# A change to a kernel

A Trainium2 kernel in raw Bass. Each change is traced through the code before it is run; then its result is given, and at the end why.

## The inputs

From the reference program:

~~~python
D_MODEL = 1024
BATCH = 1
SEQ = 512
DEPTH = 2
N_MIXERS = 3
D_FF = 2816
LN_EPS = 1e-5
ALPHA = (2 * DEPTH) ** 0.25
BETA = (8 * DEPTH) ** -0.25
GRID_W = 64
NA_HEADS = 16
NA_HEAD_DIM = D_MODEL // NA_HEADS
NA_ROWS = 8
NA_COLS = 16
NA_QB = 16
HGRN_HEAD_DIM = 128
HGRN_HEADS = D_MODEL // HGRN_HEAD_DIM
HGRN_CHUNK = 64
S5_GROUP_CH = 16
S5_STATE = 64
S5_GROUPS = D_MODEL // S5_GROUP_CH
S5_GROUP_BLOCK = 16
N_NA_LAYERS = (DEPTH + N_MIXERS - 1) // N_MIXERS
N_HGRN_LAYERS = (DEPTH + N_MIXERS - 2) // N_MIXERS
N_S5_LAYERS = (DEPTH + N_MIXERS - 3) // N_MIXERS
kernel_name = 'hybrid_na_hgrn2_s5_macaron_deepnorm_encoder'
_drawn_inputs = setup_inputs
def setup_inputs(seed: int = 0) -> dict:
    key = jax.random.key(seed)
    ks = jax.random.split(key, 24)
    d = D_MODEL
    def nrm(k, shape, s):
        return jax.random.normal(k, shape, jnp.float32) * s
    s5_shape = (N_S5_LAYERS, 2, S5_GROUPS, S5_STATE)
    n_idx = jnp.arange(S5_STATE, dtype=jnp.float32)
    return {
        'x': nrm(ks[0], (BATCH, SEQ, d), 1.0),
        'c': nrm(ks[1], (BATCH, d), 1.0),
        'ada_w': nrm(ks[2], (DEPTH, d, 9 * d), d ** -0.5),
        'ada_b': nrm(ks[3], (DEPTH, 9 * d), 0.01),
        'ln_g': 1.0 + nrm(ks[4], (DEPTH, 3, d), 0.01),
        'ln_b': nrm(ks[5], (DEPTH, 3, d), 0.01),
        'ffn_w_in': nrm(ks[6], (DEPTH, 2, d, 2 * D_FF), d ** -0.5),
        'ffn_w_out': nrm(ks[7], (DEPTH, 2, D_FF, d), BETA * D_FF ** -0.5),
        'na_w_qkv': nrm(ks[8], (N_NA_LAYERS, d, 3 * d), d ** -0.5),
        'na_rpb': nrm(ks[9], (N_NA_LAYERS, NA_HEADS, 2 * NA_ROWS - 1, 2 * NA_COLS - 1), 0.1),
        'na_w_out': nrm(ks[10], (N_NA_LAYERS, d, d), BETA * d ** -0.5),
        'hgrn_w_in': nrm(ks[11], (N_HGRN_LAYERS, d, 5 * d), d ** -0.5),
        'hgrn_lb_logits': nrm(ks[12], (2, DEPTH, d), 0.1),
        'hgrn_norm_g': 1.0 + nrm(ks[13], (N_HGRN_LAYERS, d), 0.01),
        'hgrn_w_out': nrm(ks[14], (N_HGRN_LAYERS, d, d), BETA * d ** -0.5),
        's5_a_re': -0.5 + nrm(ks[15], s5_shape, 0.01),
        's5_a_im': math.pi * n_idx + nrm(ks[16], s5_shape, 0.01),
        's5_log_dt': jax.random.uniform(ks[17], (N_S5_LAYERS, 2, S5_GROUPS), jnp.float32, math.log(1e-3), math.log(1e-1)),
        's5_b_re': nrm(ks[18], (N_S5_LAYERS, S5_GROUPS, S5_STATE, S5_GROUP_CH), (2 * S5_GROUP_CH) ** -0.5),
        's5_b_im': nrm(ks[19], (N_S5_LAYERS, S5_GROUPS, S5_STATE, S5_GROUP_CH), (2 * S5_GROUP_CH) ** -0.5),
        's5_c_re': nrm(ks[20], (N_S5_LAYERS, S5_GROUPS, S5_GROUP_CH, S5_STATE), S5_STATE ** -0.5),
        's5_c_im': nrm(ks[21], (N_S5_LAYERS, S5_GROUPS, S5_GROUP_CH, S5_STATE), S5_STATE ** -0.5),
        's5_d': nrm(ks[22], (N_S5_LAYERS, d), 1.0),
        's5_w_out': nrm(ks[23], (N_S5_LAYERS, d, 2 * d), BETA * d ** -0.5),
    }
def setup_inputs(seed=0):
    import zlib
    import numpy as np
    out = dict(_drawn_inputs(seed))
    spreads = {}
    factors = {'ada_b': 7.337, 'na_rpb': 8.0, 'hgrn_lb_logits': 8.0, 'hgrn_norm_g': 8.0}
    for name, (base, spread) in spreads.items():
        noise = np.random.default_rng([zlib.crc32(name.encode()), seed]).standard_normal(out[name].shape)
        drawn = base * np.exp(spread * noise) if base else spread * noise
        out[name] = jnp.asarray(drawn.astype(out[name].dtype))
    for name, factor in factors.items():
        out[name] = (out[name] * factor).astype(out[name].dtype)
    return out
~~~

## The kernel

This version passes the check below. Parts that the changes do not touch are left out, as marked.

~~~python
from contextlib import ExitStack
import concourse.bass as bass
from concourse import mybir
class Phase:
    def __init__(self, kind, iters, body, kt, ffn=None, layer=None, sub=None, half=None, tile0=0, mixer=None, last=False,
                 per_tile=1, ln=None):
        self.kind, self.iters, self.body, self.kt = kind, iters, body, kt
        self.ffn, self.layer, self.sub, self.half, self.tile0 = ffn, layer, sub, half, tile0
        self.mixer, self.last, self.per_tile, self.ln = mixer, last, per_tile, ln
        self.ada = None
class AdaRide:
    def __init__(self, n, ride0, layer, half0, start=0):
        self.n, self.ride0, self.layer, self.half0, self.start = n, ride0, layer, half0, start
P = 128
# ... lines 15 to 21 left out
T = 512
D = 1024
KT = D // P
# ... lines 25 to 32 left out
NA_HEADS = 16
HD = D // NA_HEADS
# ... lines 35 to 37 left out
KEYS = ROWS * KW
KEY_START = [0, 8, 24, 32]
VARIANT = [0, 1, 1, 2]
SHIFT = [16, 8, 0]
# ... lines 42 to 51 stand in the diff
class Semaphores:
    def __init__(self, sem):
        self.w_hi_done = sem("w_hi_done")
        self.w_lo_done = sem("w_lo_done")
        self.unit_done = sem("unit_done")
# ... lines 57 to 80 left out
        self.h_ready = sem("h_ready")
        self.x_ready = sem("x_ready")
        self.const_done = sem("const_done")
# ... lines 84 to 124 left out
        self.ev_done = sem("ev_done")
        self.qs_done = sem("qs_done")
        self.gs_done = sem("gs_done")
        self.vtok_mm = sem("vtok_mm")
        self.vtok_ready = sem("vtok_ready")
        self.f_done = sem("f_done")
        self.k1_done = sem("k1_done")
        self.lg_done = sem("lg_done")
        self.cum_done = sem("cum_done")
        self.dd_done = sem("dd_done")
        self.e1_done = sem("e1_done")
        self.e2_done = sem("e2_done")
        self.gs1_done = sem("gs1_done")
        self.gs2_done = sem("gs2_done")
        self.gam_done = sem("gam_done")
        self.qq_done = sem("qq_done")
        self.kk_done = sem("kk_done")
        self.qg_done = sem("qg_done")
        self.a_mm = sem("a_mm")
        self.am_ready = sem("am_ready")
        self.kkt_mm = sem("kkt_mm")
        self.kkt_ready = sem("kkt_ready")
        self.pp_mm = sem("pp_mm")
        self.st_done = sem("st_done")
        self.inter_mm = sem("inter_mm")
        self.osq_done = sem("osq_done")
        self.ms_mm = sem("ms_mm")
        self.lnv_done = sem("lnv_done")
        self.hrstd_done = sem("hrstd_done")
        self.n1_done = sem("n1_done")
        self.n2_done = sem("n2_done")
        self.hhi_done = sem("hhi_done")
        self.ho_ready = sem("ho_ready")
        self.hconst = sem("hconst")
        self.am_zero = sem("am_zero")
# ... lines 160 to 169 left out
        for half, pairs in enumerate(HALF_PAIRS):
# ... lines 171 to 179 left out
    half, ride = [4, 0], 0
# ... lines 181 to 185 left out
    unit = pair = otile = stat = 0
    uses, last_user = [0] * 5, [None] * 5
    for n, ph in enumerate(phases):
        ph.n = n
        ph.u0, ph.p0, ph.y0, ph.t0 = unit, pair, otile, stat
        ph.uses, ph.last_user = list(uses), list(last_user)
# ... lines 192 to 203 left out
def build(nc, x_in, c_in, ada_w, ada_b, ln_g, ln_b, ffn_w_in, ffn_w_out, na_w_qkv, na_rpb, na_w_out,
# ... lines 205 to 207 left out
    with ctx:
        def sb(name, shape, dt=F32, where=ctx):
            return where.enter_context(nc.sbuf_tensor(name, shape, dt))
        sb("lead", [P, 96])
        x = sb("x", [P, KT, T])
        h_hi = sb("h_hi", [P, KT, T], F32R)
        h_lo = sb("h_lo", [P, KT, T], F32R)
# ... lines 215 to 218 left out
        sq = sb("sq", [P, T])
        zsum = sb("zsum", [P, T])
        qsum = sb("qsum", [P, T])
        mean = sb("mean", [P, T])
        tok = sb("tok", [P, 4, T // P])
        h32 = [sb(f"h32_{i}", [P, T]) for i in range(2)]
        ident = sb("ident", [P, P])
        mean_w = sb("mean_w", [P, P])
        head_w = sb("head_w", [P, P])
        one = sb("one", [P, 1])
        eps_col = sb("eps_col", [P, 1])
        vec = sb("vec", [P, 3, P])
        c_silu = sb("c_silu", [P, KT])
        mods = sb("mods", [P, LAYERS, MODS, KT])
        A = sb("A", [P, NLN, KT])
        B = sb("B", [P, NLN, KT])
        M = sb("M", [P, NLN, KT])
        AG = sb("AG", [P, NLN, KT])
        AB = sb("AB", [P, NLN, KT])
        lb = sb("lb", [P, 2, KT])
        lb1 = sb("lb1", [P, 2, KT])
        small = sb("small", [P, 4, 2 * KT])
        sb("gap", [P, 120])
        reg = ExitStack()
# ... lines 243 to 246 left out
        reg = ExitStack()
# ... lines 248 to 255 left out
        reg = ExitStack()
# ... lines 257 to 273 left out
        reg = ExitStack()
        with reg:
            ohg_hi = sb("ohg_hi", [P, KT, T], F32R, where=reg)
            ohg_lo = sb("ohg_lo", [P, KT, T], F32R, where=reg)
# ... lines 278 to 280 left out
            q_raw = sb("q_raw", [P, T], where=reg)
            q_sig = sb("q_sig", [P, T], where=reg)
            v_raw = sb("v_raw", [P, T], where=reg)
# ... lines 284 to 289 stand in the diff
            e1 = [sb(f"e1_{d}", [P, T], where=reg) for d in range(2)]
            am = [sb(f"am{d}", [P, T], where=reg) for d in range(2)]
            st = [sb(f"st{d}", [P, NCH - 1, P], where=reg) for d in range(2)]
            gam = [sb(f"gam{d}", [P, NCH], where=reg) for d in range(2)]
            gam_t = [sb(f"gam_t{d}", [P, NCH], where=reg) for d in range(2)]
            keep = [sb(f"keep{d}", [P, T], BF16, where=reg) for d in range(2)]
# ... lines 296 to 302 stand in the diff
        block = ctx.enter_context(nc.Block())
# ... lines 304 to 310 stand in the diff
        def unit_of(ph, i, s):
            return ph.u0 + ph.body * i + s
        def source(ph, i, s):
            if ph.kind == "in":
                col = (ph.tile0 + s // 2) * P + (F if s % 2 else 0)
                return win[ph.layer, ph.sub, :, :, bass.ds(i * (2 * P) + col, P)]
# ... lines 317 to 323 stand in the diff
            k0 = ph.tile0 + (s % 2) * ph.kt
            return wout[ph.layer, ph.sub, :, k0:k0 + ph.kt, bass.ds(i * (2 * P) + (s // 2) * P, P)]
        def slot_free(eng, sem, ph, i, s):
# ... lines 327 to 329 left out
            else:
                eng.wait_ge(sem, unit_of(ph, i, s) - ph.body + 1)
        def lot(ph, i, s):
# ... lines 333 to 345 stand in the diff
                        convert(nxt, 0, s)
                    if s < ph.body:
                        finish(ph, ph.iters - 1, s)
# ... lines 349 to 434 left out
        def _(act):
# ... lines 436 to 439 left out
            def finish(ph, i, s):
# ... lines 441 to 451 left out
                if ph.kind == "na":
# ... lines 453 to 457 left out
                    if s == 2:
# ... lines 459 to 461 left out
                        for cb in range(CB):
                            k0 = KEY_START[cb]
# ... lines 464 to 483 stand in the diff
            def end(ph, i):
                if ph.kind == "na":
# ... lines 486 to 489 left out
                    for hp in range(2):
                        head = i * 2 + hp
                        act.wait_ge(S.neg_done, head + 1)
                        for cb in range(CB):
                            ins = nc.scalar.activation(p_sb[hp][:, cb], p_sb[hp][:, cb], ACT.Exp,
                                                       bias=p_neg[hp][:, cb:cb + 1], accum_out=p_sum[hp][:, cb:cb + 1])
# ... lines 496 to 525 stand in the diff
                    if n * KT + k >= 2:
                        act.wait_ge(S.h_ready, n * KT + k - 1)
                    nc.scalar.activation(h32[k % 2][:], x[:, k, :], ACT.Identity, bias=B[:, n, k:k + 1], scale=A[:, n, k:k + 1])
                    nc.scalar.activation(h_hi[:, k, :], x[:, k, :], ACT.Identity, bias=B[:, n, k:k + 1],
                                         scale=A[:, n, k:k + 1]).then_inc(S.h_hi_done, 1)
# ... lines 531 to 561 left out
        def _(dve):
# ... lines 563 to 571 left out
            def finish(ph, i, s):
# ... lines 573 to 582 left out
                if ph.kind == "out" and s % ph.per_tile == ph.per_tile - 1:
# ... lines 584 to 593 left out
                    else:
# ... lines 595 to 602 left out
                        nc.vector.tensor_scalar(xo, zt[j % 2][:], 1.0, None, ALU.mult).then_inc(S.x_copied, 1)
                if ph.kind == "na" and s == 1:
                    dve.wait_ge(S.unit_done, unit_of(ph, i, s) + 1)
# ... lines 606 to 611 stand in the diff
                        head = i * 2 + hp
                        dve.wait_ge(S.s_mm, head + 1)
                        dve.wait_ge(S.bias_done, head + 1)
# ... lines 615 to 639 left out
                    dve.wait_ge(S.o_copied, i + 1)
                    nc.vector.tensor_scalar(ona_hi[:, bass.ds(i, 1)], zt[0][:], 1.0, None, ALU.mult).then_inc(S.o_hi_done, 1)
# ... lines 642 to 722 stand in the diff
                if k == 0:
                    if not (isinstance(slot, int) and slot == 0):
# ... lines 725 to 882 left out
        def _(pool):
            nc.gpsimd.memset(ident[:], 0.0).then_inc(S.hconst, 1)
            pool.wait_ge(S.hconst, 1)
            nc.gpsimd.affine_select(out=ident[:], in_=ident[:], compare_op=ALU.not_equal, fill=1.0, base=0,
                                    pattern=[[-1, P]], channel_multiplier=1).then_inc(S.const_done, 1)
            nc.gpsimd.memset(zsum[:], 0.0).then_inc(S.tab_zero, 1)
# ... lines 889 to 894 stand in the diff
                nc.gpsimd.memset(qsum[:], 0.0).then_inc(S.zeroed, 1)
                pool.wait_ge(S.zeroed, 2 * (n + 1))
# ... lines 897 to 934 left out
            def hgrn_constants():
# ... lines 936 to 943 left out
                for d in range(2):
# ... lines 945 to 959 left out
                    nc.gpsimd.tensor_copy(tri[d][:], tri_f[:]).then_inc(S.hconst, 1)
                    done += 1
# ... lines 962 to 979 stand in the diff
            for ph in phases:
                if ph.kind == "na":
                    pool.wait_ge(S.unit_done, ph.u0)
                    make_mask()
                    make_bias(0)
                    with pool.Fori(1, ph.iters) as i:
                        make_bias(i)
# ... lines 987 to 993 stand in the diff
                        restart_sums(0)
                        nc.gpsimd.memset(sq[:], 0.0).then_inc(S.qsum_done, 2)
                        nc.gpsimd.memset(qsum[:], 0.0).then_inc(S.zsum_done, 1)
# ... lines 997 to 1010 left out
        def _(pe):
            def unit(ph, i, s, bank, hi, lo, first, start, stop, ready=None, at0=0, between=None):
                pe.wait_ge(S.w_lo_done, unit_of(ph, i, s) + 1)
                for k in range(ph.kt):
                    if ready is not None:
                        pe.wait_ge(ready[0], ready[1] + k + 1)
                    if between is not None and k == ph.kt - 2:
                        between(ph)
                    a, b = hi[:, at0 + k, :], lo[:, at0 + k, :]
                    nc.tensor.matmul(ps[:, bank, :], w_hi[s][:, k, :], a, start=start and k == 0, stop=False)
                    nc.tensor.matmul(ps[:, bank, :], w_hi[s][:, k, :], b, start=False, stop=False)
                    ins = nc.tensor.matmul(ps[:, bank, :], w_lo[s][:, k, :], a, start=False, stop=stop and k == ph.kt - 1)
                ins.then_inc(S.unit_done, 1)
# ... lines 1024 to 1102 left out
            def values(i, hp):
# ... lines 1104 to 1109 left out
                r = slice(64 * hp, 64 * hp + 64)
                for w in range(CB * 2):
                    cb = w // 2
# ... lines 1113 to 1163 stand in the diff
                        c = slice((ch // 2) * P, (ch // 2 + 1) * P)
# ... lines 1165 to 1189 stand in the diff
                ins = nc.tensor.transpose(ps[:, 6, t * P:t * P + rows], vrow[0:rows, t, :], ident[0:rows, 0:rows])
            ins.then_inc(S.vec_mm, 1)
# ... lines 1192 to 1201 left out
            for ph in phases:
# ... lines 1203 to 1241 left out
                if ph.kind == "na":
                    def proj(i, s):
                        if isinstance(i, int):
                            ready = (S.h_ready, KT) if s == 0 else None
                        else:
                            pe.wait_ge([S.q_ready, S.k_ready, S.v_ready][s], i)
                            ready = None
                        unit(ph, i, s, s, h_hi, h_lo, None, True, True, ready)
                    for s in range(3):
                        proj(0, s)
                    with pe.Fori(1, ph.iters) as i:
                        for s in range(3):
                            proj(i, s)
                            attend(i - 1, s)
# ... lines 1256 to 1277 stand in the diff
                for half in range(2):
                    for k in range(4):
# ... lines 1280 to 1305 left out
~~~

## The check

Each version is built for the chip and then run in the instruction-level simulator with its race detector on. The run must end, and the outputs must be finite and agree with the reference within bounds. A version can fail by a data race, a semaphore race, a deadlock, NaN or inf, wrong values, a read of memory that it has not written, or a refusal by the build. The simulator fills memory that was never written with NaN and refuses most reads of bytes that still belong to an earlier tile. The race detector takes semaphore waits and drains, with what follows from them, as order. Queue order serves between TensorE's matmuls and transposes, except in the row-tile case below; on another engine it does not order a compute instruction's write after an earlier compute instruction's read, whatever the distance. It also counts as data races, when nothing orders them, two engines on one PSUM bank and 32-partition quadrant, reads included; two matmuls from different row tiles of one tiling mode into one bank and quadrant; and two Pool instructions in which different Q7 cores both read or both write the same 16 partitions, the cores being counted from each operand's start partition. A wait on an engine's compute instruction covers its earlier compute instructions. Most reads of SBUF or PSUM bytes last written under another tensor's name are refused, padding included.

## Change 1, to the kernel above

~~~diff
--- before.py
+++ after.py
@@ -42,10 +42,13 @@
 RPB_R, RPB_C = 15, 31
 TAB_C = 64
 HEADS = 8
+HG_COL = [2, 3, 1, 0, 4]
+HG_BANK = [0, 1, 2, 0, 1]
 CH = 64
 NCH = T // CH
 HALF_PAIRS = [12, 10]
 NLN = 6
+PIPELINED = ("hg",)
 DVE_CENTRED = 4
 HM = D // 2
 HT = HM // P
@@ -284,6 +287,9 @@
             f_sig = [sb(f"f_sig{d}", [P, T], where=reg) for d in range(2)]
             gt_raw = sb("gt_raw", [P, T], where=reg)
             gt_sig = sb("gt_sig", [P, T], where=reg)
+            gt = sb("gt", [P, T], where=reg)
+            osq = sb("osq", [P, T], where=reg)
+            hold = sb("hold", [P, 2], where=reg)
             kk = [zt[0], zt[1]]
             lg = [sb(f"lg{d}", [P, T], where=reg) for d in range(2)]
             cum = [sb(f"cum{d}", [P, T], where=reg) for d in range(2)]
@@ -296,7 +302,9 @@
             tri = [sb(f"tri{d}", [P, P], U8, where=reg) for d in range(2)]
             tri_f = sb("tri_f", [P, P], where=reg)
             v_tok = h32[0]
-            kk_tok = [f_sig[0], f_sig[1]]
+            on = h32[1]
+            kk_tok = [zsum, qsum]
+            qg = [sq, mean]
         table = nc.dram_tensor("bias_rows", [NA_HEADS, RPB_R + 1, TAB_C], F32)
         ps = ctx.enter_context(nc.psum_tensor("ps", [P, 8, 512], F32))
         S = Semaphores(lambda name: ctx.enter_context(nc.semaphore(name)))
@@ -304,7 +312,7 @@
         win = ffn_w_in.rearrange("l s (k p) n -> l s p k n", p=P)
         wqkv = na_w_qkv.rearrange("l (k p) n -> l p k n", p=P)
         wna = na_w_out.rearrange("l (k p) n -> l p k n", p=P)
-        whg = hgrn_w_in.rearrange("l (k p) n -> l p k n", p=P)
+        whg = hgrn_w_in.rearrange("l (k p) (c n) -> l p k c n", p=P, n=D)
         whgo = hgrn_w_out.rearrange("l (k p) n -> l p k n", p=P)
         wout = ffn_w_out.rearrange("l s (k p) n -> l s p k n", p=P)
         ada = ada_w.rearrange("l (k p) n -> l k p n", p=P)
@@ -317,7 +325,7 @@
             if ph.kind == "na":
                 return wqkv[0, :, :, bass.ds(i * P + s * D, P)]
             if ph.kind == "hg":
-                return whg[0, :, :, bass.ds(i * P + s * D, P)]
+                return whg[0, :, :, HG_COL[s], bass.ds(i * P, P)]
             if ph.ffn is None:
                 w = wna if ph.mixer == "na" else whgo
                 return w[0, :, :, bass.ds(i * (4 * P) + s * P, P)]
@@ -333,13 +341,20 @@
             return i * 16 + 16 * (ph.uses[s] + 1)
         def drive(eng, convert, finish, end, after, ride=None):
             for n, ph in enumerate(phases):
-                with eng.Fori(1, ph.iters) as i:
+                def steps(i):
                     for s in range(ph.body):
                         convert(ph, i, s)
                         finish(ph, i - 1, s)
                         if ride is not None and ph.ada is not None:
                             ride(ph, i, s)
                     end(ph, i - 1)
+                first = 1
+                if ph.kind in PIPELINED:
+                    steps(1)
+                    steps(2)
+                    first = 3
+                with eng.Fori(first, ph.iters) as i:
+                    steps(i)
                 nxt = phases[n + 1] if n + 1 < len(phases) else None
                 for s in range(max(ph.body, 4)):
                     if nxt is not None and s < min(nxt.body, 4):
@@ -464,20 +479,74 @@
                             ins = nc.scalar.activation(v_win[:, cb], v[:, :, k0:k0 + KW], ACT.Copy)
                         ins.then_inc(S.v_ready, 1)
                 if ph.kind == "hg":
+                    hgrn_step(ph, i, s)
+            def hgrn_step(ph, i, s):
+                later = not (isinstance(i, int) and i == 0)
+                bank = ps[:, HG_BANK[s], :]
+                if s in (0, 1):
                     act.wait_ge(S.unit_done, unit_of(ph, i, s) + 1)
-                    bank = ps[:, [0, 1, 2, 0, 1][s], :]
-                    if s == 0:
-                        if not (isinstance(i, int) and i == 0):
-                            act.wait_ge(S.ho_ready, i)
-                        nc.scalar.activation(q_raw[:], bank, ACT.Copy)
-                        nc.scalar.activation(q_sig[:], bank, ACT.Sigmoid).then_inc(S.ev_done, 1)
+                    if later:
+                        act.wait_ge(S.k1_done, i * 2 + s - 1)
+                    nc.scalar.activation(f_sig[s][:], bank, ACT.Sigmoid).then_inc(S.ev_done, 1)
+                    if later:
+                        hgrn_keys(i - 1, s)
                     if s == 1:
-                        nc.scalar.activation(v_raw[:], bank, ACT.Copy).then_inc(S.ev_done, 1)
-                    if s in (2, 3):
-                        nc.scalar.activation(f_sig[s - 2][:], bank, ACT.Sigmoid).then_inc(S.ev_done, 1)
-                    if s == 4:
-                        nc.scalar.activation(gt_raw[:], bank, ACT.Copy)
-                        nc.scalar.activation(gt_sig[:], bank, ACT.Sigmoid).then_inc(S.ev_done, 1)
+                        log_f(i, 0)
+                if s == 2:
+                    log_f(i, 1)
+                    act.wait_ge(S.unit_done, unit_of(ph, i, s) + 1)
+                    if later:
+                        act.wait_ge(S.vtok_mm, i)
+                    nc.scalar.activation(v_raw[:], bank, ACT.Copy).then_inc(S.ev_done, 1)
+                    for d in range(2):
+                        n = i * 2 + d
+                        act.wait_ge(S.dd_done, n + 1)
+                        if later:
+                            act.wait_ge(S.qg_done, n - 1)
+                        nc.scalar.activation(e1[d][:], lg[d][:], ACT.Exp).then_inc(S.e1_done, 1)
+                        nc.scalar.activation(lg[d][:], lg[d][:], ACT.Exp, scale=-1.0).then_inc(S.e2_done, 1)
+                if s == 3:
+                    act.wait_ge(S.unit_done, unit_of(ph, i, s) + 1)
+                    if later:
+                        act.wait_ge(S.qq_done, i * 2)
+                        act.wait_ge(S.qs_done, i)
+                        act.wait_ge(S.n1_done, i - 1)
+                    nc.scalar.activation(q_raw[:], bank, ACT.Copy)
+                    nc.scalar.activation(q_sig[:], bank, ACT.Sigmoid).then_inc(S.ev_done, 1)
+                    if later:
+                        square(i - 1)
+                    act.wait_ge(S.vtok_mm, i + 1)
+                    nc.scalar.activation(v_tok[:], ps[:, 3, :], ACT.Copy).then_inc(S.vtok_ready, 1)
+                if s == 4:
+                    act.wait_ge(S.unit_done, unit_of(ph, i, s) + 1)
+                    if later:
+                        act.wait_ge(S.gs_done, i)
+                    nc.scalar.activation(gt_raw[:], bank, ACT.Copy)
+                    nc.scalar.activation(gt_sig[:], bank, ACT.Sigmoid).then_inc(S.ev_done, 1)
+                    for d in range(2):
+                        n = i * 2 + d
+                        act.wait_ge(S.gs2_done, n + 1)
+                        if later:
+                            act.wait_ge(S.st_done, (n - 1) * (NCH - 1))
+                        lo = 1 - d
+                        nc.scalar.activation(gam[d][:, lo:lo + NCH - 1], gam_t[d][:, lo:lo + NCH - 1], ACT.Exp).then_inc(S.gam_done, 1)
+                    if later:
+                        root(i - 1, i + 1)
+            def log_f(i, d):
+                act.wait_ge(S.f_done, i * 2 + d + 1)
+                nc.scalar.activation(lg[d][:], f_sig[d][:], ACT.Ln).then_inc(S.lg_done, 1)
+            def hgrn_keys(j, d):
+                act.wait_ge(S.kkt_mm, j * 2 + d + 1)
+                nc.scalar.activation(kk_tok[d][:], ps[:, 3, :], ACT.Copy).then_inc(S.kkt_ready, 1)
+            def square(j):
+                act.wait_ge(S.inter_mm, j * 2 + 2)
+                nc.scalar.activation(osq[:], ps[:, 7, :], ACT.Square).then_inc(S.osq_done, 1)
+            def root(j, heads_gated):
+                act.wait_ge(S.qs_done, heads_gated)
+                act.wait_ge(S.ms_mm, j + 1)
+                nc.scalar.activation(q_sig[:], ps[:, 3, :], ACT.Ln, bias=eps_col[:]).then_inc(S.lnv_done, 1)
+                act.wait_ge(S.lnv_done, j + 1)
+                nc.scalar.activation(q_sig[:], q_sig[:], ACT.Exp, scale=-0.5).then_inc(S.hrstd_done, 1)
             def wait_heads(i):
                 if not (isinstance(i, int) and i == 0):
                     act.wait_ge(S.s_mm, i * 2)
@@ -496,30 +565,11 @@
                         ins.then_inc(S.exp_done, 1)
                     act.wait_ge(S.pt_mm, i * 2 + 2)
                     nc.scalar.activation(p_key[1][:], ps[:, 5:7, :], ACT.Copy).then_inc(S.pt_ready1, 1)
-                if ph.kind == "hg":
-                    act.wait_ge(S.vtok_mm, i + 1)
-                    nc.scalar.activation(v_tok[:], ps[:, 3, :], ACT.Copy).then_inc(S.vtok_ready, 1)
+                if ph.kind == "hg" and isinstance(i, int) and i == ph.iters - 1:
                     for d in range(2):
-                        n = i * 2 + d
-                        act.wait_ge(S.f_done, n + 1)
-                        nc.scalar.activation(lg[d][:], f_sig[d][:], ACT.Ln).then_inc(S.lg_done, 1)
-                    for d in range(2):
-                        n = i * 2 + d
-                        act.wait_ge(S.dd_done, n + 1)
-                        nc.scalar.activation(e1[d][:], lg[d][:], ACT.Exp).then_inc(S.e1_done, 1)
-                        nc.scalar.activation(lg[d][:], lg[d][:], ACT.Exp, scale=-1.0).then_inc(S.e2_done, 1)
-                        act.wait_ge(S.gs2_done, n + 1)
-                        lo = 1 - d
-                        nc.scalar.activation(gam[d][:, lo:lo + NCH - 1], gam_t[d][:, lo:lo + NCH - 1], ACT.Exp).then_inc(S.gam_done, 1)
-                    for d in range(2):
-                        act.wait_ge(S.kkt_mm, i * 2 + d + 1)
-                        nc.scalar.activation(kk_tok[d][:], ps[:, 3, :], ACT.Copy).then_inc(S.kkt_ready, 1)
-                    act.wait_ge(S.inter_mm, i * 2 + 2)
-                    nc.scalar.activation(v_raw[:], ps[:, 7, :], ACT.Square).then_inc(S.osq_done, 1)
-                    act.wait_ge(S.ms_mm, i + 1)
-                    nc.scalar.activation(q_sig[:], ps[:, 3, :], ACT.Ln, bias=eps_col[:]).then_inc(S.lnv_done, 1)
-                    act.wait_ge(S.lnv_done, i + 1)
-                    nc.scalar.activation(q_sig[:], q_sig[:], ACT.Exp, scale=-0.5).then_inc(S.hrstd_done, 1)
+                        hgrn_keys(i, d)
+                    square(i)
+                    root(i, ph.iters)
             def make_h(n):
                 for k in range(KT):
                     act.wait_ge(S.norm_done, n * KT + k + 1)
@@ -606,6 +656,8 @@
                     if not (isinstance(i, int) and i == 0):
                         dve.wait_ge(S.s_mm, i * 2)
                     nc.vector.tensor_copy(k_sb[:].rearrange("p a b -> p (a b)"), ps[:, 1, :]).then_inc(S.k_ready, 1)
+                if ph.kind == "hg":
+                    hgrn_step(i, s)
             def end(ph, i):
                 if ph.kind == "na":
                     for hp in range(2):
@@ -642,81 +694,106 @@
                     dve.wait_ge(S.o_hi_done, i + 1)
                     nc.vector.tensor_tensor(ona_lo[:, bass.ds(i, 1)], zt[0][:], ona_hi[:, bass.ds(i, 1)].bitcast(F32),
                                             ALU.subtract).then_inc(S.o_ready, 1)
-                if ph.kind == "hg":
-                    hgrn_end(ph, i)
-            def hgrn_end(ph, i):
-                chunked = [lambda a: a.rearrange("p (c t) -> p c t", t=CH)] * 2
-                for d in range(2):
-                    n = i * 2 + d
-                    dve.wait_ge(S.ev_done, i * 5 + 3 + d)
-                    nc.vector.tensor_scalar(f_sig[d][:], f_sig[d][:], lb1[:, d, bass.ds(i, 1)], lb[:, d, bass.ds(i, 1)],
-                                            ALU.mult, ALU.add).then_inc(S.f_done, 1)
-                    dve.wait_ge(S.f_done, n + 1)
-                    nc.vector.tensor_scalar(kk[d][:], f_sig[d][:], -1.0, 1.0, ALU.mult, ALU.add).then_inc(S.k1_done, 1)
-                for d in range(2):
-                    n = i * 2 + d
-                    step = 1 - 2 * d
-                    dve.wait_ge(S.am_zero, 3)
-                    dve.wait_ge(S.lg_done, n + 1)
-                    if not (isinstance(i, int) and i == 0):
-                        dve.wait_ge(S.inter_mm, i * 2)
-                    nc.vector.tensor_tensor_scan(out=cum[d][:, ::step], data0=keep[d][:, ::step], data1=lg[d][:, ::step],
-                                                 initial=0.0, op0=ALU.mult, op1=ALU.add).then_inc(S.cum_done, 1)
-                    dve.wait_ge(S.cum_done, n + 1)
-                    b = cum[d][:].rearrange("p (c t) -> p c t", t=CH)
-                    ref = CH // 2 - d
-                    last = (CH - 1) * (1 - d)
-                    nc.vector.tensor_tensor(lg[d][:].rearrange("p (c t) -> p c t", t=CH), b,
-                                            b[:, :, ref:ref + 1].to_broadcast([P, NCH, CH]), ALU.subtract).then_inc(S.dd_done, 1)
-                    lo = 1 - d
-                    fro = d
-                    nxt = b[:, lo:lo + NCH - 1, ref:ref + 1].rearrange("p a b -> p (a b)")
-                    end_ = b[:, fro:fro + NCH - 1, last:last + 1].rearrange("p a b -> p (a b)")
-                    mine = b[:, fro:fro + NCH - 1, ref:ref + 1].rearrange("p a b -> p (a b)")
-                    g = gam_t[d][:, lo:lo + NCH - 1]
-                    nc.vector.tensor_tensor(g, end_, mine, ALU.subtract).then_inc(S.gs1_done, 1)
-                    dve.wait_ge(S.gs1_done, n + 1)
-                    nc.vector.tensor_tensor(g, g, nxt, ALU.add).then_inc(S.gs2_done, 1)
-                for d in range(2):
-                    n = i * 2 + d
-                    dve.wait_ge(S.e1_done, n + 1)
+                if ph.kind == "hg" and isinstance(i, int) and i == ph.iters - 1:
+                    masked(i, 0)
+                    masked(i, 1)
+                    states(i, 0)
+                    states(i, 1)
+                    normed(i)
+            def hgrn_step(i, s):
+                later = not (isinstance(i, int) and i == 0)
+                if s in (0, 1):
+                    if later:
+                        masked(i - 1, s)
+                    forget(i, s)
+                if s == 1:
+                    decay(i, 0)
+                    if later:
+                        states(i - 1, 0)
+                if s == 2:
+                    decay(i, 1)
+                    if later:
+                        states(i - 1, 1)
+                if s == 3:
+                    for d in range(2):
+                        n = i * 2 + d
+                        dve.wait_ge(S.k1_done, n + 1)
+                        dve.wait_ge(S.e2_done, n + 1)
+                        nc.vector.tensor_tensor(kk[d][:], kk[d][:], lg[d][:], ALU.mult).then_inc(S.kk_done, 1)
                     dve.wait_ge(S.qs_done, i + 1)
-                    nc.vector.tensor_tensor(e1[d][:], q_raw[:], e1[d][:], ALU.mult).then_inc(S.qq_done, 1)
-                    dve.wait_ge(S.k1_done, n + 1)
-                    dve.wait_ge(S.e2_done, n + 1)
-                    nc.vector.tensor_tensor(kk[d][:], kk[d][:], lg[d][:], ALU.mult).then_inc(S.kk_done, 1)
-                for d in range(2):
-                    n = i * 2 + d
-                    dve.wait_ge(S.am_zero, 3)
-                    dve.wait_ge(S.a_mm, n + 1)
-                    if not (isinstance(i, int) and i == 0):
-                        dve.wait_ge(S.inter_mm, i * 2)
-                    nc.vector.copy_predicated(am[d][:].rearrange("p (a b) -> p a b", b=P),
-                                              tri[d][:].rearrange("p (a b) -> p a b", a=1).to_broadcast([P, T // P, P]),
-                                              ps[:, 4, :].rearrange("p (a b) -> p a b", b=P)).then_inc(S.am_ready, 1)
-                for d in range(2):
-                    n = i * 2 + d
-                    dve.wait_ge(S.pp_mm, n + 1)
-                    dve.wait_ge(S.gam_done, n + 1)
-                    order = list(range(NCH))[::1 - 2 * d]
-                    for m, ch in enumerate(order[:-1]):
-                        new = ps[:, 5 + ch % 2, (ch // 2) * P:(ch // 2 + 1) * P]
-                        if m == 0:
-                            nc.vector.tensor_copy(st[d][:, m], new).then_inc(S.st_done, 1)
-                        else:
-                            dve.wait_ge(S.st_done, n * (NCH - 1) + m)
-                            nc.vector.scalar_tensor_tensor(out=st[d][:, m], in0=st[d][:, m - 1], scalar=gam[d][:, ch:ch + 1],
-                                                           in1=new, op0=ALU.mult, op1=ALU.add).then_inc(S.st_done, 1)
-                dve.wait_ge(S.hrstd_done, i + 1)
-                nc.vector.tensor_tensor(q_raw[:], ps[:, 7, :], q_sig[:], ALU.mult).then_inc(S.n1_done, 1)
-                dve.wait_ge(S.n1_done, i + 1)
-                dve.wait_ge(S.gs_done, i + 1)
-                nc.vector.scalar_tensor_tensor(out=gt_raw[:], in0=q_raw[:], scalar=vec[:, 2, bass.ds(i, 1)], in1=gt_raw[:],
+                    for d in range(2):
+                        n = i * 2 + d
+                        dve.wait_ge(S.e1_done, n + 1)
+                        nc.vector.tensor_tensor(e1[d][:], q_raw[:], e1[d][:], ALU.mult).then_inc(S.qq_done, 1)
+                if s == 4 and later:
+                    normed(i - 1)
+            def forget(i, d):
+                n = i * 2 + d
+                dve.wait_ge(S.ev_done, i * 5 + d + 1)
+                nc.vector.tensor_scalar(f_sig[d][:], f_sig[d][:], lb1[:, d, bass.ds(i, 1)], lb[:, d, bass.ds(i, 1)],
+                                        ALU.mult, ALU.add).then_inc(S.f_done, 1)
+                dve.wait_ge(S.f_done, n + 1)
+                if not (isinstance(i, int) and i == 0):
+                    dve.wait_ge(S.kkt_mm, n - 1)
+                nc.vector.tensor_scalar(kk[d][:], f_sig[d][:], -1.0, 1.0, ALU.mult, ALU.add).then_inc(S.k1_done, 1)
+            def decay(i, d):
+                n = i * 2 + d
+                step = 1 - 2 * d
+                dve.wait_ge(S.am_zero, 3)
+                dve.wait_ge(S.lg_done, n + 1)
+                nc.vector.tensor_tensor_scan(out=cum[d][:, ::step], data0=keep[d][:, ::step], data1=lg[d][:, ::step],
+                                             initial=0.0, op0=ALU.mult, op1=ALU.add).then_inc(S.cum_done, 1)
+                dve.wait_ge(S.cum_done, n + 1)
+                b = cum[d][:].rearrange("p (c t) -> p c t", t=CH)
+                ref = CH // 2 - d
+                last = (CH - 1) * (1 - d)
+                nc.vector.tensor_tensor(lg[d][:].rearrange("p (c t) -> p c t", t=CH), b,
+                                        b[:, :, ref:ref + 1].to_broadcast([P, NCH, CH]), ALU.subtract).then_inc(S.dd_done, 1)
+                lo = 1 - d
+                fro = d
+                nxt = b[:, lo:lo + NCH - 1, ref:ref + 1].rearrange("p a b -> p (a b)")
+                end_ = b[:, fro:fro + NCH - 1, last:last + 1].rearrange("p a b -> p (a b)")
+                mine = b[:, fro:fro + NCH - 1, ref:ref + 1].rearrange("p a b -> p (a b)")
+                g = gam_t[d][:, lo:lo + NCH - 1]
+                if not (isinstance(i, int) and i == 0):
+                    dve.wait_ge(S.gam_done, n - 1)
+                nc.vector.tensor_tensor(g, end_, mine, ALU.subtract).then_inc(S.gs1_done, 1)
+                dve.wait_ge(S.gs1_done, n + 1)
+                nc.vector.tensor_tensor(g, g, nxt, ALU.add).then_inc(S.gs2_done, 1)
+            def masked(j, d):
+                n = j * 2 + d
+                dve.wait_ge(S.am_zero, 3)
+                dve.wait_ge(S.a_mm, n + 1)
+                if not (isinstance(j, int) and j == 0):
+                    dve.wait_ge(S.inter_mm, j * 2)
+                nc.vector.memset(hold[:, d:d + 1], 0.0)
+                nc.vector.copy_predicated(am[d][:].rearrange("p (a b) -> p a b", b=P),
+                                          tri[d][:].rearrange("p (a b) -> p a b", a=1).to_broadcast([P, T // P, P]),
+                                          ps[:, 4, :].rearrange("p (a b) -> p a b", b=P)).then_inc(S.am_ready, 1)
+            def states(j, d):
+                n = j * 2 + d
+                dve.wait_ge(S.pp_mm, n + 1)
+                dve.wait_ge(S.gam_done, n + 1)
+                order = list(range(NCH))[::1 - 2 * d]
+                for m, ch in enumerate(order[:-1]):
+                    new = ps[:, 5 + ch % 2, (ch // 2) * P:(ch // 2 + 1) * P]
+                    if m == 0:
+                        nc.vector.tensor_copy(st[d][:, m], new).then_inc(S.st_done, 1)
+                    else:
+                        dve.wait_ge(S.st_done, n * (NCH - 1) + m)
+                        nc.vector.scalar_tensor_tensor(out=st[d][:, m], in0=st[d][:, m - 1], scalar=gam[d][:, ch:ch + 1],
+                                                       in1=new, op0=ALU.mult, op1=ALU.add).then_inc(S.st_done, 1)
+            def normed(j):
+                dve.wait_ge(S.hrstd_done, j + 1)
+                nc.vector.tensor_tensor(on[:], ps[:, 7, :], q_sig[:], ALU.mult).then_inc(S.n1_done, 1)
+                dve.wait_ge(S.n1_done, j + 1)
+                dve.wait_ge(S.gs_done, j + 1)
+                nc.vector.scalar_tensor_tensor(out=on[:], in0=on[:], scalar=vec[:, 2, bass.ds(j, 1)], in1=gt[:],
                                                op0=ALU.mult, op1=ALU.mult).then_inc(S.n2_done, 1)
-                dve.wait_ge(S.n2_done, i + 1)
-                nc.vector.tensor_scalar(ohg_hi[:, bass.ds(i, 1)], gt_raw[:], 1.0, None, ALU.mult).then_inc(S.hhi_done, 1)
-                dve.wait_ge(S.hhi_done, i + 1)
-                nc.vector.tensor_tensor(ohg_lo[:, bass.ds(i, 1)], gt_raw[:], ohg_hi[:, bass.ds(i, 1)].bitcast(F32),
+                dve.wait_ge(S.n2_done, j + 1)
+                nc.vector.tensor_scalar(ohg_hi[:, bass.ds(j, 1)], on[:], 1.0, None, ALU.mult).then_inc(S.hhi_done, 1)
+                dve.wait_ge(S.hhi_done, j + 1)
+                nc.vector.tensor_tensor(ohg_lo[:, bass.ds(j, 1)], on[:], ohg_hi[:, bass.ds(j, 1)].bitcast(F32),
                                         ALU.subtract).then_inc(S.ho_ready, 1)
             def ada_steps(slot, k, w, width, arrived):
                 dve.wait_ge(*arrived)
@@ -889,6 +966,8 @@
             def restart_sums(n):
                 if n > 0:
                     pool.wait_ge(S.stat_done, 2 * n)
+                    if n == 4:
+                        pool.wait_ge(S.inter_mm, 2 * HEADS)
                 else:
                     pool.wait_ge(S.tab_init, 16)
                 nc.gpsimd.memset(zsum[:], 0.0).then_inc(S.zeroed, 1)
@@ -962,18 +1041,22 @@
                     pool.wait_ge(S.hconst, done)
                 nc.gpsimd.memset(tri_f[:, 0:1], 0.0).then_inc(S.am_zero, 1)
             def gates(i):
-                pool.wait_ge(S.ev_done, i * 5 + 1)
+                later = not (isinstance(i, int) and i == 0)
+                pool.wait_ge(S.ev_done, i * 5 + 4)
                 nc.gpsimd.tensor_tensor(q_raw[:], q_raw[:], q_sig[:], ALU.mult).then_inc(S.qs_done, 1)
                 pool.wait_ge(S.ev_done, i * 5 + 5)
-                nc.gpsimd.tensor_tensor(gt_raw[:], gt_raw[:], gt_sig[:], ALU.mult).then_inc(S.gs_done, 1)
+                if later:
+                    pool.wait_ge(S.n2_done, i)
+                nc.gpsimd.tensor_tensor(gt[:], gt_raw[:], gt_sig[:], ALU.mult).then_inc(S.gs_done, 1)
                 for d in range(2):
                     n = i * 2 + d
                     lo = 1 - d
                     pool.wait_ge(S.qq_done, n + 1)
                     pool.wait_ge(S.gam_done, n + 1)
-                    pool.wait_ge(S.gs2_done, n + 1)
+                    if later:
+                        pool.wait_ge(S.inter_mm, n - 1)
                     part = lambda a: a.rearrange("p (c t) -> p c t", t=CH)[:, lo:lo + NCH - 1]
-                    nc.gpsimd.tensor_tensor(part(cum[d][:]), part(e1[d][:]),
+                    nc.gpsimd.tensor_tensor(part(qg[d][:]), part(e1[d][:]),
                                             gam[d][:, lo:lo + NCH - 1].rearrange("p (a b) -> p a b", b=1).to_broadcast([P, NCH - 1, CH]),
                                             ALU.mult).then_inc(S.qg_done, 1)
             first = True
@@ -987,7 +1070,8 @@
                 if ph.kind == "hg":
                     pool.wait_ge(S.unit_done, ph.u0)
                     hgrn_constants()
-                    with pool.Fori(0, ph.iters) as i:
+                    gates(0)
+                    with pool.Fori(1, ph.iters) as i:
                         gates(i)
                 if ph.kind == "out" and ph.last:
                     if first:
@@ -1113,51 +1197,42 @@
                     ins = nc.tensor.matmul(ps[r, 7, (CB - 1 - cb) * P:(CB - cb) * P], v_key[:, w, r], p_key[hp][:, w, :],
                                            start=w % 2 == 0, stop=w % 2 == 1)
                 ins.then_inc(S.pv_mm, 1)
-            def hgrn(i, part):
-                first = isinstance(i, int) and i == 0
-                if part == 0:
-                    pe.wait_ge(S.ev_done, i * 5 + 2)
-                    if first:
-                        pe.wait_ge(S.const_done, 3)
-                    else:
-                        pe.wait_ge(S.lnv_done, i)
-                    for b in range(T // P):
-                        ins = nc.tensor.transpose(ps[:, 3, b * P:(b + 1) * P], v_raw[:, b * P:(b + 1) * P], ident[:])
-                    ins.then_inc(S.vtok_mm, 1)
-                if part in (1, 2):
-                    d = part - 1
-                    n = i * 2 + d
+            def values_by_token(i):
+                pe.wait_ge(S.ev_done, i * 5 + 3)
+                if not (isinstance(i, int) and i == 0):
+                    pe.wait_ge(S.kkt_ready, i * 2)
+                for b in range(T // P):
+                    ins = nc.tensor.transpose(ps[:, 3, b * P:(b + 1) * P], v_raw[:, b * P:(b + 1) * P], ident[:])
+                ins.then_inc(S.vtok_mm, 1)
+            def hgrn(j, part):
+                first = isinstance(j, int) and j == 0
+                if part in (0, 1):
+                    d = part
+                    n = j * 2 + d
                     pe.wait_ge(S.kk_done, n + 1)
                     pe.wait_ge(S.qq_done, n + 1)
-                    if part == 2 or not first:
+                    if part == 1 or not first:
                         pe.wait_ge(S.am_ready, n)
-                    half = CH // 2
-                    for ch in range(NCH):
-                        key0 = CH * (ch % 2)
-                        col0 = P * (ch // 2)
-                        early, late = (0, half) if d == 0 else (half, 0)
-                        nc.tensor.matmul(ps[key0:key0 + CH, 4, col0 + key0 + late:col0 + key0 + late + half],
-                                         kk[d][:, ch * CH:(ch + 1) * CH], e1[d][:, ch * CH + late:ch * CH + late + half],
-                                         start=True, stop=True)
-                        e = slice(ch * CH + early, ch * CH + early + half)
-                        ins = nc.tensor.matmul(ps[key0 + early:key0 + early + half, 4, e], kk[d][:, e], e1[d][:, e],
-                                               start=True, stop=True)
+                    for b in range(T // P):
+                        c = slice(b * P, (b + 1) * P)
+                        ins = nc.tensor.matmul(ps[:, 4, c], kk[d][:, c], e1[d][:, c], start=True, stop=True)
                     ins.then_inc(S.a_mm, 1)
-                    if d == 0:
-                        pe.wait_ge(S.vtok_ready, i + 1)
+                    if d == 1:
+                        pe.wait_ge(S.kkt_ready, n)
+                    elif first:
+                        pe.wait_ge(S.vtok_ready, 1)
                     else:
-                        pe.wait_ge(S.kkt_ready, n)
+                        pe.wait_ge(S.lnv_done, j)
                     for b in range(T // P):
                         c = slice(b * P, (b + 1) * P)
                         ins = nc.tensor.transpose(ps[:, 3, c], kk[d][:, c], ident[:])
                     ins.then_inc(S.kkt_mm, 1)
-                if part in (3, 4):
-                    d = part - 3
-                    n = i * 2 + d
+                if part in (1, 2):
+                    d = part - 1
+                    n = j * 2 + d
+                    pe.wait_ge(S.vtok_ready, j + 1)
                     pe.wait_ge(S.kkt_ready, n + 1)
-                    if d == 1:
-                        pe.wait_ge(S.st_done, n * (NCH - 1))
-                    elif not first:
+                    if d == 1 or not first:
                         pe.wait_ge(S.st_done, n * (NCH - 1))
                     for ch in range(NCH):
                         r = slice(CH * (ch % 2), CH * (ch % 2 + 1))
@@ -1165,25 +1240,28 @@
                         ins = nc.tensor.matmul(ps[:, 5 + ch % 2, (ch // 2) * P:(ch // 2 + 1) * P], kk_tok[d][r, c], v_tok[r, c],
                                                start=True, stop=True)
                     ins.then_inc(S.pp_mm, 1)
-                if part == 4:
+                if part == 3:
+                    if not first:
+                        pe.wait_ge(S.n1_done, j)
                     for d in range(2):
-                        n = i * 2 + d
-                        if d == 0 and not first:
-                            pe.wait_ge(S.n1_done, i)
+                        n = j * 2 + d
                         pe.wait_ge(S.am_ready, n + 1)
                         for b in range(T // P):
                             c = slice(b * P, (b + 1) * P)
                             nc.tensor.matmul(ps[:, 7, c], v_tok[:, c], am[d][:, c], start=d == 0 and b == 0, stop=False,
                                              skip_group_check=True)
+                    for d in range(2):
+                        n = j * 2 + d
                         pe.wait_ge(S.qg_done, n + 1)
                         order = list(range(NCH))[::1 - 2 * d]
                         for m, ch in enumerate(order[1:]):
                             pe.wait_ge(S.st_done, n * (NCH - 1) + m + 1)
-                            ins = nc.tensor.matmul(ps[:, 7, ch * CH:(ch + 1) * CH], st[d][:, m], cum[d][:, ch * CH:(ch + 1) * CH],
+                            ins = nc.tensor.matmul(ps[:, 7, ch * CH:(ch + 1) * CH], st[d][:, m], qg[d][:, ch * CH:(ch + 1) * CH],
                                                    start=False, stop=d == 1 and m == NCH - 2, skip_group_check=True)
                         ins.then_inc(S.inter_mm, 1)
-                    pe.wait_ge(S.osq_done, i + 1)
-                    nc.tensor.matmul(ps[:, 3, :], head_w[:], v_raw[:], start=True, stop=True).then_inc(S.ms_mm, 1)
+                if part == 4:
+                    pe.wait_ge(S.osq_done, j + 1)
+                    nc.tensor.matmul(ps[:, 3, :], head_w[:], osq[:], start=True, stop=True).then_inc(S.ms_mm, 1)
             pe.wait_ge(S.const_done, 3)
             pe.wait_ge(S.small_in, 16 * 7)
             for t, rows in enumerate((120, 120, 48)):
@@ -1256,22 +1334,27 @@
                     for s in range(3):
                         attend(ph.iters - 1, s)
                 if ph.kind == "hg":
-                    banks = [0, 1, 2, 0, 1]
                     def proj(i, s):
                         u = i * 5 + s
-                        if not isinstance(i, int) or s >= 3:
+                        if not (isinstance(i, int) and i == 0) or s >= 3:
                             pe.wait_ge(S.ev_done, u - [1, 1, 4, 2, 2][s])
-                        unit(ph, i, s, banks[s], h_hi, h_lo, None, True, True, (S.h_ready, 4 * KT) if isinstance(i, int) and s == 0 else None)
+                        unit(ph, i, s, HG_BANK[s], h_hi, h_lo, None, True, True,
+                             (S.h_ready, 4 * KT) if isinstance(i, int) and i == 0 and s == 0 else None)
+                    def head(i):
+                        for s in range(5):
+                            proj(i, s)
+                            if s == 4:
+                                pe.wait_ge(S.vtok_ready, i + 1)
+                            hgrn(i - 1, s)
+                            if s == 3:
+                                values_by_token(i)
                     for s in range(5):
                         proj(0, s)
-                    with pe.Fori(1, ph.iters) as i:
-                        for s in range(3):
-                            proj(i, s)
-                            hgrn(i - 1, s)
-                        hgrn(i - 1, 3)
-                        hgrn(i - 1, 4)
-                        proj(i, 3)
-                        proj(i, 4)
+                        if s == 3:
+                            values_by_token(0)
+                    head(1)
+                    with pe.Fori(2, ph.iters) as i:
+                        head(i)
                     for s in range(5):
                         hgrn(ph.iters - 1, s)
             for t in range(T // P):
~~~

### Trace

**Step 1, the hunks in order.**
- Constants: `HG_COL` and `HG_BANK` reorder the five projections, and `PIPELINED` is new.
- Region: `gt`, `osq` (2 KiB per partition each) and `hold` (8 bytes) are added.
- Aliases: `on = h32[1]`, `kk_tok = [zsum, qsum]`, `qg = [sq, mean]`.
- `whg` becomes five-dimensional and `source` uses it.
- `drive` peels trips 1 and 2 for "hg".
- ACT: the per-head work moves from `end` to `hgrn_step`, with a tail for the last head.
- DVE: `forget`, `decay`, `masked`, `states` and `normed` are spread over steps 0 to 4.
- Pool: a wait for `n == 4` in `restart_sums`, new `gates` waits, and `gates(0)` peeled.
- PE: `values_by_token` is split out, the bank 4 products become full 128×128, parts are renumbered, and `head` is new.

**Step 2, columns and banks.** `HG_COL = [2, 3, 1, 0, 4]` puts the two forget gates at s=0,1, values at 2, query at 3 and gate at 4. ACT stores `f_sig[s]`, `v_raw`, `q_raw`, `gt_raw` in that order, so each column reaches its buffer. For PE, `u - [1, 1, 4, 2, 2][s]` at head 1 gives 4, 5, 3, 6, 7. Bank 0 was last read at event 4, bank 1 at 5, bank 2 at 3, then bank 0 at 6 and bank 1 at 7. All five agree.

**Step 3, peeled trips.** `steps(1)` finishes head 0, `steps(2)` head 1, and the loop from 3 finishes heads 2 to 6. The trailing code finishes 7, and `i == ph.iters - 1` runs the drain there only. `later` is false for head 0 alone. Does `slot_free` treat integer 1 as the first trip? Its condition lies in lines 327 to 329, which are left out, as is `ride`. This stays open.

**Step 4, bank 3.** In `head(i)` the users are key transpose 0, key transpose 1, values of head i, then the mean square. With j=i-1:
- transpose 0 waits `lnv_done` j, or `vtok_ready` 1 for head 0;
- transpose 1 waits `kkt_ready` n;
- values wait `kkt_ready` i*2;
- the mean square follows `pe.wait_ge(S.vtok_ready, i + 1)`.

Each wait names the ACT read of the previous contents. In the final drain no values intervene, and part 2 has waited for both key copies before part 4.

**Step 5, banks 4 to 7.** The product for n waits `am_ready` n, so `masked` of n-1 has read bank 4. Banks 5 and 6 wait `st_done` n*7, which matches seven increments per direction. Row tile 0 writes bank 5 and row tile 64 bank 6, so two row tiles never share a bank. Bank 7 waits `n1_done` j, and `normed` itself waits `hrstd_done`, after ACT's square. Both masked products now precede the state products. Only the first matmul has `start`, so the d=1 masked products and the state products add.

**Step 6, does the schedule cycle?** Take heads 1 and 2, with PE in `head(2)`.
- Part 0 of head 1 needs `kk_done` from DVE step 3 of head 1, and `am_ready` 2 from DVE step 1 of head 1. Both are earlier.
- Part 1 needs `masked(1,0)` and `hgrn_keys(1,0)`, at step 0 of head 2.
- Part 2 needs `states(1,0)`, DVE step 1. That follows `decay(2,0)`, whose logarithm is in ACT step 1 behind `hgrn_keys(1,1)`; PE issued that transpose in part 1.
- Part 3 needs `states(1,1)`, DVE step 2, behind `decay(2,1)`. ACT runs `log_f(i, 1)` at the start of step 2.
- ACT step 3 then needs `inter_mm` 4 and `vtok_mm` 3, both issued before PE's fifth projection.
- `root(1, 3)` needs `qs_done` 3, the first operation of `gates(2)`, which comes before that call's `n2_done` wait.

No cycle appears among the printed waits.

**Step 7, overwrites across heads.** `f_sig` waits `k1_done` n-1, the count that covers n-2, and ACT's own logarithm read is covered by its `dd_done` wait. `kk` waits `kkt_mm` n-1, after which PE has read it twice. `e1` waits `qg_done`, and PE's read is covered by the `kkt_mm` wait in `hgrn_keys`. `gam` waits `st_done` (n-1)*7, and the Pool read of it was covered by the `qg_done` wait at s=2. `gam_t` waits `gam_done` n-1. `q_sig` is rewritten after `n1_done` i-1 and, in `root`, after `qs_done`. `gt` waits `n2_done` i; `gt_raw` waits `gs_done` i. `am` and `st` are behind `inter_mm` j*2 in `masked`. `v_tok` waits `vtok_mm` i+1, which PE issues after the last product reading the old one. `hold` is never read, and DVE waits on its own later semaphores between its writes. The counts hold at 1, 2 and 7.

**Step 8, ACT's exponent pair.** `e1[d]` reads `lg[d]` and the next ACT instruction overwrites it in place. The change keeps this pair adjacent and adds only a wait before it. The Trainium skill's PSUM page describes the ScalarE queue as strict FIFO, though that says nothing about completion. No new hazard is introduced between the two.

**Step 9, shared statistics buffers.** `kk_tok` writes `zsum` and `qsum` after PE's key transposes, hence after PE's previous statistics. `qg` writes `sq` and `mean` after DVE's query product, downstream of the whole fourth norm. Chunks read from `qg` are 1..7 for d=0 and 0..6 for d=1, exactly those Pool writes. These are the same named tensors, so their bytes keep their name. For the next norm, Pool zeroes the sums after `pool.wait_ge(S.inter_mm, 2 * HEADS)`, and 16 is the final count. Is that call made before Pool's `gates`? It would then deadlock. Only `restart_sums(0)` is printed; the other call sites are in omitted lines.

**Step 10, the full product in bank 4.** Previously some quarters and the cross-chunk blocks were skipped. Now a late key meets an early query, where the exponent spans a whole chunk and could grow large or overflow. `copy_predicated` takes only selected elements over `am`, which was zeroed, and the old code never wrote the rest, so `tri` cannot have selected it. A non-finite value there would be left in PSUM and not copied. The lower bound `lb` also limits the decay. A residual risk remains if a non-finite intermediate is itself counted.

**Step 11, space and operands.** Growth is 4104 bytes and the total cannot be formed. Pool touches only SBUF, VectorE never takes two PSUM inputs, and the matmul outputs are one bank at most.

**Step 12, weighing.** No printed line yields a fault. The riskiest new access is `kk_tok` and `qg` in the statistics buffers; for `kk_tok` it is closed by the `inter_mm` wait in `restart_sums`. The remaining doubts, in order, are its call position (deadlock), the integer test in `slot_free` (race), and overflow in bank 4. The forecast is a pass.

Verdict before the run: it passes the check (chance of passing: 69 in 100).

### Result

The version produced NaN or inf.

~~~text
NonfiniteError: ps has 302 nonfinite elements, 0.4608154296875%
~~~

## Trying a fix

Step 10 named the risk. The message's 302 elements at 0.4608% imply 65,536, one 128×512 bank of `ps`. Bank 4 is likely, since `ps[:, 4, c]` receives unmasked early-query, late-key products. The repair tried here is not to form them; the predicate acts too late.

~~~diff
--- before.py
+++ after.py
@@ -1214,7 +1214,15 @@
                     if part == 1 or not first:
                         pe.wait_ge(S.am_ready, n)
-                    for b in range(T // P):
-                        c = slice(b * P, (b + 1) * P)
-                        ins = nc.tensor.matmul(ps[:, 4, c], kk[d][:, c], e1[d][:, c], start=True, stop=True)
+                    half = CH // 2
+                    for ch in range(NCH):
+                        key0 = CH * (ch % 2)
+                        col0 = P * (ch // 2)
+                        early, late = (0, half) if d == 0 else (half, 0)
+                        nc.tensor.matmul(ps[key0:key0 + CH, 4, col0 + key0 + late:col0 + key0 + late + half],
+                                         kk[d][:, ch * CH:(ch + 1) * CH], e1[d][:, ch * CH + late:ch * CH + late + half],
+                                         start=True, stop=True)
+                        e = slice(ch * CH + early, ch * CH + early + half)
+                        ins = nc.tensor.matmul(ps[key0 + early:key0 + early + half, 4, e], kk[d][:, e], e1[d][:, e],
+                                               start=True, stop=True)
                     ins.then_inc(S.a_mm, 1)
                     if d == 1:
~~~

The two smaller products per chunk pair late queries with all keys and early queries with early keys, so no exponent spans the chunk in the growing direction. The passing version used these same shapes. The last matmul still raises `a_mm` once per direction, and no space is added. What remains is a fault the stop hid in later heads, or a deadlock at the unprinted call of `restart_sums` for `n == 4`. A pass is more likely than not. Chance of passing: 82 in 100.

The patched version passed the check.

The pass bears out the cause and the likely reading of bank 4; it was not run on a chip. The patch cures the overflow: the large-by-large entries are no longer formed. It gives up the change's full 128×128 products, with sixteen smaller matmuls per direction where the change had four, and keeps the new schedule. The deadlock that the forecast feared at an unprinted `restart_sums` call did not occur in the run.

## Why change 1 failed

The stated check fails a version by NaN or inf, and the message names `ps`, not an output: here a non-finite value on the way fails the run, even if no output takes it. For d=0, the exponents of an early query and a late key add over up to 63 steps, so each factor can be finite while the product passes the fp32 range; for d=1 the halves swap. Before the change, the split by `early, late = (0, half) if d == 0 else (half, 0)` kept large factors from meeting.

On a chip the bad entries would likely be harmless: `copy_predicated` should leave them unselected, and the next `start=True` overwrites them. That was not run, and the lines that shape `tri_f`, from which `tri` is copied, are left out.

The trace in hindsight. Step 10 reached the place and even said that the exponent there spans a whole chunk and "could grow large or overflow". It then set this aside with "A non-finite value there would be left in PSUM and not copied", and kept only a residual risk "if a non-finite intermediate is itself counted", although the check lists NaN or inf as a failure. Step 12 ranked this doubt last, and its "No printed line yields a fault" was false: the printed matmul into bank 4 does.

"The lower bound `lb` also limits the decay" was assumed without a number. No printed line gives such a floor for `lb`, and the decay is multiplied over as many as 63 steps.

The removed lines showed the danger. For d=0 the old first matmul took all keys of one chunk against the late queries only, and the second took early keys against early queries; for d=1 the halves swap. Within a chunk, that left out exactly the large-by-large quarter. The loop over chunks also left out the cross-chunk blocks, in which large factors of two different chunks can meet as well. It was the protection against overflow, not merely an economy made possible by the mask.

The other two doubts, the placement of `restart_sums` and the integer test in `slot_free`, rest on omitted lines. The patch touches neither, and the patched version passed.

To carry over. When a change widens a product of exponentials and relies on a later mask, bound the exponent of every newly computed entry, masked ones included. Ask whether the removed split into halves was what kept large factors from meeting.
